# A change to a kernel

A Trainium2 kernel in raw Bass. Each change is traced through the code before it is run; then its result is given, and at the end why.

## The inputs

From the reference program:

~~~python
D_MODEL = 1024
BATCH = 1
SEQ = 512
DEPTH = 1
CHUNK = 64
N_META = 16
N_HEADS = 8
HEAD_DIM = 64
V_HEAD_DIM = 2 * HEAD_DIM
ATT_QK = N_HEADS * 2 * HEAD_DIM
ATT_V = N_HEADS * V_HEAD_DIM
CONV_CH = D_MODEL
CONV_K = 31
D_FF = 2816
FFN_CONV_K = 3
QB = 128
NEG_INF = -1e30
IN_COLS = 2 * ATT_QK + ATT_V + 2 * CONV_CH + 2 * D_MODEL
DEPTH_2 = 2
EXPAND = 2
D_MIX = EXPAND * D_MODEL
D_CONV = D_MIX // 2
D_RET = D_MIX - D_CONV
CONV_GROUPS = 8
CONV_K_2 = 3
RET_HEADS = 8
RET_HEAD_DIM = D_RET // RET_HEADS
CHUNK_2 = 128
ROPE_BASE = 10000.0
NORM_EPS = 1e-6
IN_COLS_2 = 4 * D_CONV + 4 * D_RET
_drawn_inputs = setup_inputs
def setup_inputs(seed=0):
    out = dict(first_inputs(seed))
    for name, value in second_inputs(seed + 1).items():
        if name != "x":
            out[name + "_2"] = value
    return out
def setup_inputs(seed=0):
    import zlib
    import numpy as np
    out = dict(_drawn_inputs(seed))
    spreads = {}
    factors = {'conv_ln_b': 3.718}
    for name, (base, spread) in spreads.items():
        noise = np.random.default_rng([zlib.crc32(name.encode()), seed]).standard_normal(out[name].shape)
        drawn = base * np.exp(spread * noise) if base else spread * noise
        out[name] = __import__('jax').numpy.asarray(drawn.astype(out[name].dtype))
    for name, factor in factors.items():
        out[name] = (out[name] * factor).astype(out[name].dtype)
    return out
~~~

## The kernel

This version passes the check below. Parts that the changes do not touch are left out, as marked.

~~~python
import concourse.bass as bass
from concourse import mybir
from contextlib import ExitStack
class Signal:
    def __init__(self, sem, by=1):
        self.sem, self.by = sem, by
        self.n, self.at, self.known = 0, {}, None
    def begin(self):
        self.known, self.at, self.n = self.at, {}, 0
    def up(self, *step):
        self.n += self.by
        if step:
            self.here(*step)
        return self.sem, self.by
# ... lines 15 to 23 left out
        self.eng, self.seen = eng, {}
    def wait_ge(self, *signals):
        high = {}
        for signal, value in filter(None, signals):
            high[signal] = max(high.get(signal, 0), value)
        for signal, value in high.items():
            if self.seen.get(signal, 0) < value:
                self.eng.wait_ge(signal.sem, value)
                self.seen[signal] = value
# ... lines 33 to 68 left out
):
    F = mybir.dt.float32
    R = mybir.dt.float32r
# ... lines 72 to 74 left out
    AX = mybir.AxisListType
    D = 1024
    KT = 8
    NM = 16
    T1 = 528
    TQ = 514
    Q0 = 14
    T2 = 512
    NH = 8
# ... lines 84 to 89 left out
    with ctx:
# ... lines 91 to 105 left out
        o_c = o_nlo + 8 * T1 * 4
# ... lines 107 to 132 left out
        cv = const("cv", [128, KT, 47])
        cf = const("cf", [128, 177])
# ... lines 135 to 148 left out
        CB, CLNW, CLNB, WMIX, WFFN, WFIN, PRE, POST, CW2 = 31, 32, 33, 34, 35, 36, 37, 39, 41
# ... lines 150 to 153 left out
        C = at("c", [128, KT, TQ], F, o_c)
        CLO = at("clo", [128, KT, TQ], R, o_c)
        U = at("u", [128, KT, 558], F, o_u)
        M = at("m", [128, KT, TQ], F, o_u)
        MLO = at("mlo", [128, KT, TQ], R, o_u)
        K = at("k", [128, NH, T1], F, o_k)
# ... lines 160 to 171 left out
        XHI = [at(f"xhi{i}", [128, 4, 264], R, o_v + 4224 * i) for i in range(4)]
        o_xs = (o_ga + 6144, o_q, o_q + 4224, o_ga + 1024)
        XLO, XS = [[at(f"{n}{i}", [128, 4, 264], dt, o) for i, o in enumerate(o_xs)] for n, dt in (("xlo", R), ("xs", F))]
# ... lines 175 to 181 left out
        TAPS, EARLY_SUM = at("taps", [128, 2, 2, 31], F, o_end + 512), at("early_sum", [128, 2, 2], F, o_end + 1024)
# ... lines 183 to 187 left out
        ps_h = ctx.enter_context(nc.psum_tensor("ps", [128, 4096], F))
        P = ps_h[:, :]
# ... lines 190 to 197 left out
        SHI, SLO, SF = [[at(f"{n}{i}", [128, 4, 258], dt, o_c + 32768 + 8256 * i + o) for i in range(4)]
# ... lines 199 to 207 left out
        THI = [at(f"thi{i}", [128, 4, 256], R, o_c + 8192 * i) for i in range(4)]
        TLO = [at(f"tlo{i}", [128, 4, 256], R, o_c + 8192 * i + 4096) for i in range(4)]
# ... lines 210 to 233 left out
        VTK += [temp("vtk2", [128, 4, 128]), at("vtk3", [128, 4, 128], F, o_c + 65536 - 2048)]
# ... lines 235 to 245 left out
        CAUSAL = FAR[:, 0:128].unsqueeze(1).to_broadcast([128, 4, 128])
# ... lines 247 to 285 left out
        turns = [[n != 1 or ss_ is not SEVEN for n in range(len(ss_))] for _, ss_ in plan]
# ... lines 287 to 321 left out
        before = [max((r for r in range(s) if place[r] == place[s]), default=None) for s in range(len(slots))]
        rawbuf = [u % 2 for u in range(len(plan))]
        follows = [next((v for v in range(u + 1, len(plan)) if rawbuf[v] == rawbuf[u]), None) for u in range(len(plan))]
        sevens = [u for u in range(len(plan)) if plan[u][1] is SEVEN]
# ... lines 326 to 345 left out
        class Weights:
# ... lines 347 to 359 left out
            def room(self, s):
                return before[s] is None or before[s] in self.gone
# ... lines 362 to 375 left out
            def take(self, ahead=None):
                self.taken += 1
                self.fill(self.taken + (self.far if ahead is None else ahead))
            def done(self, s=None):
                self.gone.add(next(i for i in range(len(slots)) if i not in self.gone) if s is None else s)
# ... lines 381 to 394 left out
        IN_SEVENS = [(kind, j) for j in range(1, 4) for kind in ("in_g", "in_u")] + [("in_k", j) for j in range(4)]
        def gates_in(j):
            return [K[:, 6 + c, :] for c in range(2)] if j % 2 else SG
        def in_banks(q):
            return [[0, 1, 2], [3, 4, 5]][IN_SEVENS.index(q) % 2]
# ... lines 400 to 416 left out
        CONV_AT = []
        for i in range(32):
            n = EARLY[i] if i < len(EARLY) else QUARTERS[i % 4] if i < 31 else len(conv_left)
# ... lines 420 to 425 stand in the diff
        for i in range(32):
            if i >= 2 and ORDER[(i - 2) % 4] == 3:
# ... lines 428 to 444 left out
        ROWS = [(0, 31, conv_dw_w[0]), (CB, 1, conv_dw_b), (CLNW, 1, conv_ln_w), (CLNB, 1, conv_ln_b),
# ... lines 446 to 460 left out
        RESCALE += [("sum_high", 1), ("sum_high", 2)]
        for i, j in ((1, 0), (2, 3), (0, None), (3, None)):
            RESCALE += [("sum_low", i)] + ([("sum_high", j)] if j is not None else [])
        PI_PARTS = (6.28125, 0.0019378662109375, -2.562999725341797e-06, 3.958120942115784e-09, 1.0253376273028358e-11)
        TABLES = ["float", "angle", "turns", "whole"] + [("less", c) for c in PI_PARTS] + ["bound", "sines", "wait", "square", "cosine"]
        TOKEN_SUMS = [("copy", 0), ("copy", 1), ("negative", 0)] + [("first", n) for n in range(4)] + [("third", 0), ("second", 0)] + \
# ... lines 467 to 496 left out
        T, V, A, G = [Signal(sem(f"{n}_done")) for n in ("tensor", "vector", "scalar", "gpsimd")]
# ... lines 498 to 502 left out
        QUARTER_IN, SUM_IN, THIRD_IN = [[Signal(sem(f"{n}_in{i}"), 16) for i in range(2)] for n in ("quarter", "sum", "third")]
# ... lines 504 to 520 left out
        def sums_in(l):
            return [t for i in range(4) for t in (A("th", l, i), V("tl", l, i))]
# ... lines 523 to 526 left out
        def tensor_program(eng):
# ... lines 528 to 533 left out
            def emptied(banks, *steps):
                for b in banks:
                    empty[b] = list(steps)
# ... lines 537 to 560 left out
            def tile(name, n, xh, xl, ready, evicted, x0=0, midway=None):
# ... lines 562 to 572 left out
                emptied(banks[0], evicted)
            def two_tiles(names, zd, banks, ks, xh, xl, ready):
                for i, k in enumerate(ks):
                    s = next_slot()
                    final = i == len(ks) - 1
                    products(s, k, xh, xl, ready, zd, i == 0, final, names if final else [(), ()], banks=banks)
                    T.here("gone", s)
            def seven(q, banks, hook, direct, sums, evicted):
                s0 = slot[0]
                slot[0] += 4
                (ah, al, _), (ch, cl, _), (bh, bl, _), (dh, dl, _) = [split_views(s0 + i) for i in range(4)]
                left, right = slice(0, 128), slice(128, 256)
                width = direct(0, 0)[0].shape[-1]
                o_a, o_b, o_c = [P[:, 512 * b:512 * b + width] for b in banks]
                def product(n, o, s, wh, wl, x, start, stop, *after):
                    xh, xl, ready = x
                    on.wait_ge(low_in(s), *after)
                    for k in range(4):
                        on.wait_ge(*ready[k])
                        for i, (w, m) in enumerate(((wh, xh), (wh, xl), (wl, xh))):
                            mm = eng.matmul(o, w[:, k, :], m[:, k, :], start=start and k + i == 0, stop=stop and k == 3 and i == 2,
                                            skip_group_check=True)
                    mm.then_inc(*T.up(q, n))
                product(1, o_a, s0, ah[:, 0:4, :], al[:, 0:4, :], direct(0, 0), True, True, *free(banks[0]))
                hook(0)
                product(2, o_b, s0, ah[:, 4:8, :], al[:, 4:8, :], direct(1, 0), True, True, *free(banks[1]))
                T.here("gone", s0)
                hook(1)
                product(3, o_a, s0 + 2, bh[:, :, left], bl[:, :, left], sums(0), False, True, A(q, "first"))
                hook(2)
                product(4, o_c, s0 + 1, ch, cl, sums(1), True, True, *free(banks[2]))
                T.here("gone", s0 + 1)
                hook(3)
                product(5, o_a, s0 + 2, bh[:, :, right], bl[:, :, right], sums(2), False, True, A(q, "second"))
                T.here("gone", s0 + 2)
                hook(4)
                product(6, o_c, s0 + 3, dh[:, :, left], dl[:, :, left], direct(1, 1), False, True, A(q, "fifth"))
                hook(5)
                product(7, o_a, s0 + 3, dh[:, :, right], dl[:, :, right], sums(3), False, True, A(q, "third"))
                T.here("gone", s0 + 3)
                emptied([banks[1]], V(q, "11"))
                emptied([banks[2]], V(q, "12"))
                emptied([banks[0]], A(q, "21"))
                hook(6)
            warm(4)
            on.wait_ge(FM_IN("in"), G("ident"))
            eng.transpose(P[:, 3584:3592], FM[0:KT, :], ident[0:KT, 0:KT]).then_inc(*T.up("wmix"))
            emptied([7], A("wmix"))
            def turn_x(fs, part, bank):
                c = 0
                for f in fs:
                    for t in PARTS_X[part][1]:
# ... lines 625 to 628 left out
                        if t in (2, 4):
                            turned.then_inc(*T.up(*(("turn_x", fs[0], part) if f == fs[-1] else ())))
                        if fs[0] == 0 and t < 2:
                            warm(4 if t == 0 else 2)
                        c += n
                emptied([bank], A("h", fs[0], part))
# ... lines 635 to 687 left out
            turned.then_inc(*T.up("cv"))
            emptied([2], A("cv"))
            on.wait_ge(FR_IN("in"), *free(3))
            eng.transpose(P[:, 1536:1624], FA[0:88, :], ident[0:88, 0:88])
            eng.transpose(P[:, 1624:1713], FB[0:89, :], ident[0:89, 0:89]).then_inc(*T.up("cf"))
            emptied([3], A("cf"))
            for q in IN_SEVENS:
                seven(q, in_banks(q), lambda m: None,
                      lambda r, c: (NHI[:, 4 * r:4 * r + 4, 264 * c:264 * c + 264], NLO[:, 4 * r:4 * r + 4, 264 * c:264 * c + 264],
                                    [tokens_in(4 * r + k) for k in range(4)]),
                      lambda i: (XHI[i], XLO[i], [(A("in_high", i), V("in_low", i))] * 4), None)
            T.here("keys")
            def turn_values(h):
                src, b = VT[h % 2], 2 * PAIR["turn_v", h]
                on.wait_ge(A("vt", h), *free(b, b + 1))
                for t in range(4):
# ... lines 704 to 716 left out
            for n in range(2):
                emptied([6 + n], V("tap", 6 + n, 30))
# ... lines 719 to 736 left out
            def mini_scores():
                on.wait_ge(V("mini_upper"), V("mini_lower"), *[t for h in range(NH) for t in key_in(h)], *free(6))
                for h in range(NH):
                    mm = eng.matmul(P[0:NM, MB + 4 * h:MB + 4 * h + 4], K[:, h, 0:NM], BDQ[:, h, :], start=True, stop=True)
                mm.then_inc(*T.up("mini_scores"))
                emptied([6], V("mini_var"))
            for i, (kind, f) in enumerate(GATES):
                tile(("gate", i), TQ, NHI, NLO, tokens_in, A("gate_" + kind, f), Q0, {9: ln_mean, 12: ln_var}.get(i))
# ... lines 745 to 750 left out
            def scores(i):
                h, t, nk = head(i)
                sv, c0, banks = where(i)
                for a, b in [(0, nk)] if t < 3 else [(0, NM), (NM, nk)]:
                    for m in range(2):
                        r = slice(64 * m, 64 * m + 64)
                        on.wait_ge(A("q", h), *key_in(h), *free(*banks[m]))
                        eng.matmul(sv[:, m, c0 + a:c0 + b], Q[r, h, 2 + 128 * t:130 + 128 * t], K[r, h, a:b], start=True, stop=True) \
# ... lines 759 to 783 left out
            def head_out(h, *evicted):
# ... lines 785 to 788 left out
                emptied([b], *evicted)
# ... lines 790 to 848 left out
            def mixed_in(k, part=None):
                if k == 7:
                    return [t for n in (range(2) if part is None else [part]) for t in (A("mh", 7, n), V("ml", 7, n))]
# ... lines 852 to 892 left out
                for t, n in enumerate(SIZES):
                    on.wait_ge(V("ffn_dg", t))
                    eng.matmul(places[t], ones[0:n, :], DGF[0:n, t, 0:n], start=True, stop=True).then_inc(*T.up("ffn_spread", t))
            def up_seven(j, banks):
                seven(("up", j), banks, lambda m: None,
                      lambda r, c: (NHI[:, 4 * r:4 * r + 4, SPAN[c]], NLO[:, 4 * r:4 * r + 4, SPAN[c]], [ffn_in(1)(4 * r + k) for k in range(4)]),
                      lambda i: (SHI[i], SLO[i], [(A("sum_high", i), V("sum_low", i))] * 4), None)
            for g, (ja, jb) in enumerate(GROUPS):
                for j in range(ja, jb):
                    if j == 0:
                        names = [("up", c) for c in range(2)]
                        banks = [(2 * PAIR[n], 2 * PAIR[n] + 1) for n in names]
                        two_tiles(names, [tile_dst(PAIR[n], TQ)[1] for n in names], banks, HALVES, NHI, NLO, ffn_in(g))
# ... lines 906 to 912 left out
                            tile(("up", f), TQ, NHI, NLO, ffn_in(g), A("zr", f) if g else V("zr", f))
# ... lines 914 to 917 left out
                            tile(("up", f), TQ, NHI, NLO, ffn_in(g), A("zr", f) if g else V("zr", f))
# ... lines 919 to 955 left out
                    emptied([b + 1], A("r_final"))
            def ret_seven(l, q, banks, hook):
                ready = ret_in(l)
                seven(q, banks, hook,
                      lambda r, c: (NHI[:, 4 * r:4 * r + 4, TWO[c]], NLO[:, 4 * r:4 * r + 4, TWO[c]], [ready(4 * r + k) for k in range(4)]),
                      lambda i: (THI[i], TLO[i], [(A("th", l, i), V("tl", l, i))] * 4), None)
            def add_scores(l, p, c):
                z1, z2 = 512 * R0, 512 * R1
                on.wait_ge(V("rot", l, p, "k", c), V("rot", l, p, "q", c), *free(R0))
                for n in range(4):
                    x = slice(128 * n, 128 * n + 128)
# ... lines 967 to 1097 left out
            for l in range(2):
                T.here("layer", l)
                for p in range(4):
# ... lines 1101 to 1120 left out
                    for name, bb, ks in (("v", bv, 2), ("z", bz, 4)):
                        if name == "v" and p % 2 or name == "z" and p:
                            continue
                        width = 1024 // ks
                        for k in range(KT):
# ... lines 1126 to 1130 left out
                            for i, (x_, w_) in enumerate(((NHI, hi), (NLO, hi), (NHI, lo))):
                                for t in range(4):
# ... lines 1133 to 1135 left out
                                    mm = eng.matmul(P[:, 512 * b:512 * b + width], x_[:, k, 128 * t:128 * t + 128], w_[:, k % ks, :],
# ... lines 1137 to 1152 left out
                    for n, kind in enumerate("xcbz"):
# ... lines 1154 to 1170 left out
                        else:
                            ret_seven(l, ("conv_" + kind, l, p), sets[3 + n], hook)
# ... lines 1173 to 1193 left out
        def scalar_program(eng):
            on = On(eng)
            side, beats = Side(), Beats()
            def high(s):
# ... lines 1198 to 1201 left out
                if before[s] is not None:
# ... lines 1203 to 1212 left out
            sd_read = [None]
            def tick(n):
# ... lines 1215 to 1221 stand in the diff
                d11, d12 = dst[0][:, 0:width], dst[0][:, width:2 * width]
                d21, d22 = dst[1][:, 0:width], dst[1][:, width:2 * width]
                w.fill(s0 + 1)
                on.wait_ge(T(q, 1), *first_free)
                eng.activation(d11, o_a, ACT.Copy).then_inc(*A.up(q, "first"))
                hook(0)
                w.done(s0)
                hook(1)
                w.fill(s0 + 3)
                on.wait_ge(T(q, 3))
                eng.activation(d12, o_a, ACT.Copy).then_inc(*A.up(q, "second"))
                hook(2)
                w.fill(s0 + 2)
                w.done(s0 + 1)
                on.wait_ge(T(q, 4), *second_free)
                eng.activation(d22, o_c, ACT.Copy).then_inc(*A.up(q, "fifth"))
# ... lines 1238 to 1244 stand in the diff
                w.done(s0 + 3)
                on.wait_ge(T(q, 7), V(q, "22"))
                eng.activation(d21, o_a, ACT.Copy, scale=-1.0).then_inc(*A.up(q, "21"))
                hook(6)
# ... lines 1249 to 1258 left out
            def put_x(fs, part, bank):
                x, n = PARTS_X[part][0], len(fs)
                z = P[:, 512 * bank:512 * bank + n * (x.stop - x.start)].rearrange("p (f c) -> p f c", f=n)
                on.wait_ge(T("turn_x", fs[0], part))
                eng.activation(H[:, fs[0]:fs[0] + n, x], z, ACT.Copy).then_inc(*A.up("h", fs[0], part))
# ... lines 1264 to 1327 left out
            def gate_sigmoid(j, c):
# ... lines 1329 to 1332 left out
                eng.activation(gates_in(j)[c], gates_in(j)[c] if j else tile_dst(c, T1)[0], ACT.Sigmoid).then_inc(*A.up("sg", j, c))
            def high_sum(i):
                on.wait_ge(*[V("in_sum", n) for n in range(4)])
                eng.activation(XHI[i], XS[i], ACT.Copy, scale=-1.0 if i == 0 else 1.0).then_inc(*A.up("in_high", i))
# ... lines 1337 to 1341 left out
            on.wait_ge(T("cv"))
            eng.activation(cv.rearrange("p k r -> p (k r)"), P[:, 1024:1024 + 376], ACT.Copy).then_inc(*A.up("cv"))
            on.wait_ge(T("cf"))
            eng.activation(cf, P[:, 1536:1536 + 177], ACT.Copy).then_inc(*A.up("cf"))
            for q in IN_SEVENS:
                kind, j = q
                n = 2 * j
                def hook(m):
                    if q == IN_SEVENS[0] and m < 2:
                        high_sum(2 + m)
                    if kind == "in_u" and m == 0:
                        for c in range(2):
# ... lines 1354 to 1362 stand in the diff
                eng.activation(V_[:, 1:5, 128 * h:128 * h + 128], P[:, b:b + 512].rearrange("p (t c) -> p t c", t=4), ACT.Copy) \
                    .then_inc(*A.up("v", h))
                on.wait_ge(T("turn_vm", h), G("meta"))
# ... lines 1366 to 1382 left out
            def ln_square(f):
                on.wait_ge(V("centre", f), f > 1 and V("squares", f - 2))
                eng.activation(SQ[f % 2], C[:, f, :], ACT.Square).then_inc(*A.up("ln_square", f))
            for i, (kind, f) in enumerate(GATES):
                w.take()
                w.done()
                z = tile_dst(PAIR["gate", i], TQ)[0]
                on.wait_ge(T("gate", i))
                if kind == "c":
                    on.wait_ge(V("tap", f, 30))
                    eng.activation(M[:, f, :], z, ACT.Sigmoid).then_inc(*A.up("gate_c", f))
                else:
                    on.wait_ge(A("ln_spread") if f > 5 else T("var", 4) if f == 5 else None)
                    eng.activation(GA[:, f, :], z, ACT.Sigmoid).then_inc(*A.up("gate_a", f))
                if i == 9:
                    for g in range(5):
# ... lines 1399 to 1402 left out
                elif i == 13:
                    on.wait_ge(T("ln_spread", 4))
                    eng.activation(LNR, z3, ACT.Copy).then_inc(*A.up("ln_spread"))
                    for g in range(KT):
                        on.wait_ge(V("ln_scaled", g))
                        eng.activation(C[:, g, :], C[:, g, :], ACT.Silu, bias=cv[:, g, CLNB:CLNB + 1]).then_inc(*A.up("silu", g))
# ... lines 1409 to 1411 left out
            def ln_split(fs):
                for f in fs:
                    if f < KT:
                        on.wait_ge(A("silu", f), T("gate", 15))
                        eng.activation(NHI[:, f, 0:TQ], C[:, f, :], ACT.Copy).then_inc(*A.up("ch", f))
# ... lines 1417 to 1524 left out
            def ffn_token(f):
                on.wait_ge(V("out", f), A("cv"), A("cf"))
                eng.activation(NHI[:, f, 0:TQ], H[:, f, Q0:T1], ACT.Copy, scale=cv[:, f, WFFN:WFFN + 1]).then_inc(*A.up("nh", f, False))
# ... lines 1528 to 1543 left out
            def evicted(f):
# ... lines 1545 to 1548 left out
            def up_taps(f, step_after=False):
# ... lines 1550 to 1554 left out
                on.wait_ge(*evicted(f), A("cv"), A("cf"), b is not None and V("f", b if b >= NFF else b + NFF))
                eng.activation(y, z, ACT.Identity, bias=cf[:, 132 + f:133 + f], scale=cf[:, f:f + 1]).then_inc(*A.up("tap", f))
# ... lines 1557 to 1571 left out
            def up_out(f, scaled, carry=False):
                n, b = YBUF[f], y_before[f]
                if scaled:
                    on.wait_ge(T("up", f), b is not None and V("taps", b))
                    eng.activation(ZR[n][:, 0:TQ], tile_dst(PAIR["up", f], TQ)[0], ACT.Copy).then_inc(*A.up("zr", f))
# ... lines 1577 to 1598 left out
            def rescale():
                for what, f in RESCALE:
# ... lines 1601 to 1603 left out
                    elif what == "sum_high":
                        on.wait_ge(*[V("token_sum", i) for i in range(4)])
                        eng.activation(SHI[f], SF[f], ACT.Copy, scale=-1.0 if f == 0 else 1.0).then_inc(*A.up("sum_high", f))
# ... lines 1607 to 1698 left out
            def token_sums(l):
                for what, n in TOKEN_SUMS:
# ... lines 1701 to 1706 left out
                    elif what == "high":
                        on.wait_ge(V("t2", l), *[V("t4", l, i) for i in range(4)] if n in (0, 3) else
                                   [V("t1", l, 3)] if n == 1 else [V("t3", l)])
                        eng.activation(THI[n], TF[n], ACT.Copy, scale=-1.0 if n == 0 else 1.0).then_inc(*A.up("th", l, n))
# ... lines 1711 to 1724 left out
            def mix_out():
                def early():
# ... lines 1727 to 1776 left out
            def out_keep(f, n, z, x):
                on.wait_ge(A("square_mix", f, n))
                eng.activation(OX[:, f, x], z, ACT.Copy, scale=cv[:, f, POST:POST + 1]).then_inc(*A.up("ox", f, n))
# ... lines 1780 to 1823 left out
            for l in range(2):
# ... lines 1825 to 1914 left out
                def conv_unit(p, kind):
# ... lines 1916 to 1928 left out
                    elif kind == "z":
# ... lines 1930 to 1944 left out
                for p in range(4):
# ... lines 1946 to 2007 left out
                    for n, kind in enumerate("xcbz"):
                        if kind == "x":
                            dst, frees = XA, [[xa_free[c] or T("rb", l)] + ([T("r_final")] if l == 0 and not xa_free[c] else []) for c in range(2)]
                        elif kind == "b":
                            dst, frees = [MXF[:, 2 * p + c, :] for c in range(2)], [sums_in(l)] * 2
                        else:
                            if kind == "z" or (l, p, kind) == (1, 0, "c"):
# ... lines 2015 to 2017 left out
                            if pa_free[0] is None and l == 0:
# ... lines 2019 to 2046 left out
                        ret_seven(("conv_" + kind, l, p), dst, sets[3 + n], frees, hook)
                        side.add(conv_unit(p, kind))
# ... lines 2049 to 2068 left out
        def vector_program(eng):
            on = On(eng)
            side, beats = Side(), Beats()
            def low(s):
# ... lines 2073 to 2077 left out
                eng.tensor_tensor(lo, raw, hi.bitcast(F), ALU.subtract).then_inc(*V.up("lo", s))
# ... lines 2079 to 2113 left out
            def newton(step, o, v, a, *after):
                on.wait_ge(*after)
                eng.reciprocal(o, a).then_inc(*V.up())
                on.wait_ge(V.now())
                eng.scalar_tensor_tensor(a, o, -0.5, o, ALU.mult, ALU.mult).then_inc(*V.up())
                on.wait_ge(V.now())
# ... lines 2120 to 2126 stand in the diff
                d11, d12 = dst[0][:, 0:width], dst[0][:, width:2 * width]
                d21, d22 = dst[1][:, 0:width], dst[1][:, width:2 * width]
                w.fill(s0 + 1)
                hook(0)
                w.done(s0)
                on.wait_ge(T(q, 2), A(q, "first"))
                eng.tensor_tensor(d11, o_b, d11, ALU.add).then_inc(*V.up(q, "11"))
                hook(1)
                w.fill(s0 + 3)
                hook(2)
                w.fill(s0 + 2)
                w.done(s0 + 1)
# ... lines 2139 to 2145 stand in the diff
                eng.tensor_tensor(d12, o_c, d12, ALU.add).then_inc(*V.up(q, "12"))
                hook(5)
                w.done(s0 + 3)
                hook(6)
# ... lines 2150 to 2168 left out
            def low_x(f, part):
                x = PARTS_X[part][0]
                on.wait_ge(A("xh", part, f))
                eng.tensor_tensor(NLO[:, f, x], NX[:, f, x], NHI[:, f, x].bitcast(F), ALU.subtract).then_inc(*V.up("xl", part, f))
            xq = [[NX[:, 4 * r:4 * r + 4, 264 * c:264 * c + 264] for c in range(2)] for r in range(2)]
            IN_SUMS = {1: (xq[0][0], xq[0][1], ALU.subtract), 0: (XS[1], xq[1][1], ALU.add), 2: (xq[1][1], xq[0][1], ALU.subtract),
                       3: (XS[0], xq[1][0], ALU.subtract)}
# ... lines 2176 to 2181 left out
            def low_sum(i):
                on.wait_ge(A("in_high", i))
                if i == 0:
                    eng.scalar_tensor_tensor(XLO[0], XS[0], -1.0, XHI[0].bitcast(F), ALU.mult, ALU.subtract).then_inc(*V.up("in_low", 0))
                else:
                    eng.tensor_tensor(XLO[i], XS[i], XHI[i].bitcast(F), ALU.subtract).then_inc(*V.up("in_low", i))
# ... lines 2188 to 2236 left out
            w.done()
            w.fill(7)
# ... lines 2239 to 2255 stand in the diff
                        z = bank_dst(6 + f % 2)[0]
                        if tap == 0:
                            on.wait_ge(V("u", f), A("cv"), A("cf"), V("tap", f - 2, 30) if j else V("u", 1))
                            eng.tensor_scalar(z, src, c, cv[:, f, CB:CB + 1], ALU.mult, ALU.add).then_inc(*V.up("tap", f, 0))
                        else:
                            on.wait_ge(V("tap", f, tap - 1))
# ... lines 2262 to 2267 stand in the diff
                        eng.tensor_tensor(LNS, C[:, 0, :], C[:, 1, :], ALU.add).then_inc(*V.up("sum", 1))
                    elif f > 1:
                        on.wait_ge(V("sum", f - 1), V("tap", f, 30), V("early", f // 2))
                        eng.tensor_tensor(LNS, LNS, C[:, f, :], ALU.add).then_inc(*V.up("sum", f))
                    yield
            def gated(j):
                for c in range(2):
                    z = U[:, 2 * j + c, 30:558] if j else tile_dst(2 + c, T1)[0]
                    if j:
                        on.wait_ge(*halves_of(("in_u", j), c))
# ... lines 2278 to 2280 left out
                    eng.tensor_tensor(U[:, 2 * j + c, 30:558], z, gates_in(j)[c], ALU.mult).then_inc(*V.up("u", 2 * j + c))
                side.add(conv_steps(j))
            for q in IN_SEVENS:
                kind, j = q
                dst = {"in_g": gates_in(j), "in_u": [U[:, 2 * j + c, 30:558] for c in range(2)], "in_k": [K[:, 2 * j + c, :] for c in range(2)]}[kind]
                def hook(m):
# ... lines 2287 to 2289 left out
                    if m < 2:
                        low_sum(2 + m)
# ... lines 2292 to 2298 stand in the diff
                w.take()
                w.done()
                side.run(8)
            for i in range(2):
# ... lines 2303 to 2305 left out
                eng.tensor_reduce(na[:, i:i + 1], LAM[:, 2 * i, :], AX.X, ALU.add).then_inc(*V.up("lambda", i))
            on.wait_ge(A("lambda"))
            eng.tensor_tensor(neglam, nx[:, 1:2], nx[:, 0:1], ALU.subtract).then_inc(*V.up())
            on.wait_ge(V.now())
            eng.tensor_scalar(neglam, neglam, -LAM_INIT, None, ALU.add).then_inc(*V.up("neglam"))
            on.wait_ge(A("cv"), A("cf"))
            eng.tensor_scalar(wsub, cf[:, 176:177], 1.0 - LAM_INIT, None, ALU.mult).then_inc(*V.up("wsub"))
            def ln_centre(fs):
                for f in fs:
                    if f < KT:
                        on.wait_ge(T("mean"), V("tap", f, 30))
                        eng.tensor_tensor(C[:, f, :], C[:, f, :], z3, ALU.subtract).then_inc(*V.up("centre", f))
# ... lines 2318 to 2330 left out
            for i in range(16):
# ... lines 2332 to 2346 left out
                elif i == 13:
# ... lines 2348 to 2351 left out
                    for f in range(KT):
                        on.wait_ge(A("ln_spread"), V("centre", f))
                        eng.scalar_tensor_tensor(C[:, f, :], C[:, f, :], cv[:, f, CLNW:CLNW + 1], LNR, ALU.mult, ALU.mult) \
                            .then_inc(*V.up("ln_scaled", f))
            def ln_split(fs):
                for f in fs:
                    g = f - 1
                    if g >= 0:
                        on.wait_ge(A("ch", g))
                        eng.tensor_tensor(CLO[:, g, :], C[:, g, :], NHI[:, g, 0:TQ].bitcast(F), ALU.subtract).then_inc(*V.up("cl", g))
# ... lines 2362 to 2365 left out
            def highest(i):
# ... lines 2367 to 2373 left out
                eng.tensor_reduce(ast[:, i % 8, 0:2], sv[:, :, c0:c0 + nk], AX.X, ALU.max, negate=True).then_inc(*V.up("max", i))
# ... lines 2375 to 2404 left out
            def head_split(h):
                on.wait_ge(A("mh", h))
                eng.tensor_tensor(MLO[:, h, :], M[:, h, :], MHI[:, h, 0:TQ].bitcast(F), ALU.subtract).then_inc(*V.up("ml", h))
# ... lines 2408 to 2411 left out
            def mini(i):
                if i == 0:
                    on.wait_ge(T("mini_turned"))
                    eng.tensor_reduce(nx[0:32, 0:1], P[0:32, MB + 64:MB + 80], AX.X, ALU.max, negate=True).then_inc(*V.up("mini_max"))
# ... lines 2416 to 2508 left out
            for n, x in enumerate(cuts):
                on.wait_ge(A("mh", 7, n))
                eng.tensor_tensor(MLO[:, 7, x], M[:, 7, x], MHI[:, 7, x].bitcast(F), ALU.subtract).then_inc(*V.up("ml", 7, n))
# ... lines 2512 to 2514 left out
            def ffn_token(f):
# ... lines 2516 to 2519 left out
                eng.scalar_tensor_tensor(NLO[:, f, 0:TQ], H[:, f, Q0:T1], cv[:, f, WFFN:WFFN + 1], NHI[:, f, 0:TQ].bitcast(F),
                                         ALU.mult, ALU.subtract).then_inc(*V.up("nl", f, False))
# ... lines 2522 to 2534 left out
            on.wait_ge(A("cv"), A("cf"))
            eng.tensor_tensor(wfp, cv[:, :, WFIN], cv[:, :, PRE], ALU.mult).then_inc(*V.up())
            eng.tensor_tensor(wf2, cv[:, :, WFIN], cv[:, :, WFIN], ALU.mult).then_inc(*V.up("wfp"))
# ... lines 2538 to 2558 left out
            def up_rest(f):
# ... lines 2560 to 2564 left out
                on.wait_ge(A("tap", f))
                eng.scalar_tensor_tensor(y, z[1], cf[:, 44 + f:45 + f], y, ALU.mult, ALU.add).then_inc(*V.up())
                on.wait_ge(V.now())
                eng.scalar_tensor_tensor(y, z[2], cf[:, 88 + f:89 + f], y, ALU.mult, ALU.add).then_inc(*V.up("taps", f))
# ... lines 2569 to 2575 left out
                if f >= NFF:
                    on.wait_ge(A("ah", f))
                    eng.tensor_tensor(ALO[:, jl, :], AF[:, jl, :], AHI[:, jl, :].bitcast(F), ALU.subtract).then_inc(*V.up("al", f))
                yield False
            def up_out(f, scaled, carry=False):
                n, b = YBUF[f], y_before[f]
                if not scaled:
                    on.wait_ge(T("up", f), A("ffn_spread"), b is not None and V("taps", b))
                    eng.tensor_tensor(ZR[n][:, 0:TQ], tile_dst(PAIR["up", f], TQ)[0], rbc[:, 0:TQ], ALU.mult).then_inc(*V.up("zr", f))
# ... lines 2585 to 2605 left out
            def rescale():
                x = [[NF[:, 4 * r:4 * r + 4, SPAN[c]] for c in range(2)] for r in range(2)]
                sums = {1: (x[0][0], x[0][1], ALU.subtract, ("scaled", 3)), 2: (x[1][1], x[0][1], ALU.subtract, ("scaled", 7)),
                        0: (SF[1], x[1][1], ALU.add, ("token_sum", 1)), 3: (SF[0], x[1][0], ALU.subtract, ("token_sum", 0))}
                for what, f in RESCALE:
# ... lines 2611 to 2618 left out
                    elif what == "low":
                        on.wait_ge(A("nh", f, True), *[V("token_sum", i) for i in range(4)])
                        eng.tensor_tensor(NLO[:, f, 0:TQ], NF[:, f, 0:TQ], NHI[:, f, 0:TQ].bitcast(F), ALU.subtract).then_inc(*V.up("nl", f, True))
                    elif what == "sum_low":
                        on.wait_ge(A("sum_high", f))
                        if f == 0:
                            eng.scalar_tensor_tensor(SLO[0], SF[0], -1.0, SHI[0].bitcast(F), ALU.mult, ALU.subtract).then_inc(*V.up("sum_low", 0))
                        else:
                            eng.tensor_tensor(SLO[f], SF[f], SHI[f].bitcast(F), ALU.subtract).then_inc(*V.up("sum_low", f))
# ... lines 2628 to 2768 left out
            def token_sums(l):
# ... lines 2770 to 2773 left out
                for what, n in TOKEN_SUMS:
                    if what == "negative":
                        on.wait_ge(V("wfp"), region)
                        eng.tensor_scalar(nst[:, 8:12], cv[:, 4:8, PRE + 1] if l else wfp[:, 4:8], -1.0, None, ALU.mult).then_inc(*V.up("t_neg", l))
# ... lines 2778 to 2781 left out
                    elif what == "third":
                        on.wait_ge(*[A("xw", l, 1, i) for i in range(4)], region)
                        eng.tensor_tensor(TF[2], XW[1], XW[0], ALU.subtract).then_inc(*V.up("t3", l))
# ... lines 2785 to 2791 left out
                    elif what == "low":
                        on.wait_ge(A("th", l, n))
                        if n == 0:
                            eng.scalar_tensor_tensor(TLO[0], TF[0], -1.0, THI[0].bitcast(F), ALU.mult, ALU.subtract).then_inc(*V.up("tl", l, 0))
                        else:
                            eng.tensor_tensor(TLO[n], TF[n], THI[n].bitcast(F), ALU.subtract).then_inc(*V.up("tl", l, n))
                    yield
            def mix_low(l, *ks):
                for k in ks:
                    on.wait_ge(A("mixh", l, k))
                    eng.tensor_tensor(MXL[:, k, :], MXF[:, k, :], MXH[:, k, :].bitcast(F), ALU.subtract).then_inc(*V.up("mixl", l, k))
            def mix_out():
                def early():
# ... lines 2805 to 3167 left out
        def gpsimd_program(eng):
# ... lines 3169 to 3183 left out
            def low(s):
                hi, lo, raw = split_views(s)
                on.wait_ge(A("hi", s))
                eng.tensor_tensor(lo, raw, hi.bitcast(F), ALU.subtract).then_inc(*G.up("lo", s))
# ... lines 3188 to 3190 left out
            on.wait_ge(T("cf"))
            eng.memset(U[:, :, 0:30], 0.0).then_inc(*G.up("pad"))
# ... lines 3193 to 3219 left out
        def sync_program(eng):
# ... lines 3221 to 3241 left out
            for n, src in enumerate((lambda_q1, lambda_k1, lambda_q2, lambda_k2)):
                eng.dma_start(LAM[:, n, :], src.to_broadcast([128, 64])).then_inc(*LAM_IN.up())
# ... lines 3244 to 3253 left out
            for s, (u, box, final) in enumerate(slots):
                if s == slots.index((first_ffn + 1, BY_COL[0], False)):
                    on.wait_ge(V("nl", 7, False))
                    eng.dma_start(TI, positions_2[0].unsqueeze(0).to_broadcast([128, T2])).then_inc(*POS_IN.up("in"))
# ... lines 3258 to 3260 left out
                elif s == len(slots) - 14:
                    on.wait_ge(T("mixed_all"))
                    eng.dma_start(PBC, post_norm_2[1:2, :].to_broadcast([128, D])).then_inc(*PBC_IN.up("in"))
# ... lines 3264 to 3335 left out
~~~

## The check

Each version is built for the chip and then run in the instruction-level simulator with its race detector on. The run must end, and the outputs must be finite and agree with the reference within bounds. A version can fail by a data race, a semaphore race, a deadlock, NaN or inf, wrong values, a read of memory that it has not written, or a refusal by the build. The simulator fills memory that was never written with NaN and refuses most reads of bytes that still belong to an earlier tile.

## Change 1, to the kernel above

~~~diff
--- before.py
+++ after.py
@@ -420,6 +420,9 @@
             CONV_AT.append(conv_left[:n])
             conv_left = conv_left[n:]
         SPARE, spare_turn = {}, [0]
+        def third_at(q):
+            b = in_banks(q)[0]
+            return P[:, 512 * b:512 * b + 1536].rearrange("p (g c) -> p g c", g=3)[:, 0:3:2, 264:396]
         def spare_bank(i, *name):
             spare_turn[0] += i > 6
             SPARE[name] = 5 + spare_turn[0] % (2 if i < 32 and any(CONV_AT[i:]) else 3)
@@ -1215,7 +1218,7 @@
                 beats.tick()
                 w.prep()
                 side.run(n)
-            def seven(q, dst, banks, first_free, second_free, hook, width=256):
+            def seven(q, dst, banks, first_free, second_free, hook, width=256, third=None):
                 s0 = w.taken
                 w.taken += 4
                 o_a, _, o_c = [P[:, 512 * b:512 * b + width] for b in banks]
@@ -1238,7 +1241,10 @@
                 hook(3)
                 w.done(s0 + 2)
                 on.wait_ge(T(q, 5))
-                eng.activation(d21, o_a, ACT.Copy).then_inc(*A.up(q, "third"))
+                if third is None:
+                    eng.activation(d21, o_a, ACT.Copy).then_inc(*A.up(q, "third"))
+                else:
+                    eng.activation(third, o_a.rearrange("p (g c) -> p g c", g=2), ACT.Copy).then_inc(*A.up(q, "third"))
                 hook(4)
                 w.fill(s0 + 4)
                 hook(5)
@@ -1354,9 +1360,9 @@
                             gate_sigmoid(j, c)
                     tick(1)
                 if kind == "in_g":
-                    seven(q, gates_in(j), in_banks(q), *[(V("u", n - 4 + c),) if j > 1 else () for c in range(2)], hook, width=264)
+                    seven(q, gates_in(j), in_banks(q), *[(V("u", n - 4 + c),) if j > 1 else () for c in range(2)], hook, width=264, third=third_at(q))
                 else:
-                    seven(q, [U[:, n + c, 30:558] if kind == "in_u" else K[:, n + c, :] for c in range(2)], in_banks(q), (), (), hook, width=264)
+                    seven(q, [U[:, n + c, 30:558] if kind == "in_u" else K[:, n + c, :] for c in range(2)], in_banks(q), (), (), hook, width=264, third=third_at(q))
             def turn_values(h):
                 b = 1024 * PAIR["turn_v", h]
                 on.wait_ge(T("turn_v", h))
@@ -2120,7 +2126,7 @@
                 eng.tensor_tensor(a, a, v, ALU.mult).then_inc(*V.up())
                 on.wait_ge(V.now())
                 eng.scalar_tensor_tensor(o, a, 1.5, o, ALU.add, ALU.mult).then_inc(*V.up(*step))
-            def seven(q, dst, banks, hook, width=256):
+            def seven(q, dst, banks, hook, width=256, third=None):
                 s0 = w.taken
                 w.taken += 4
                 _, o_b, o_c = [P[:, 512 * b:512 * b + width] for b in banks]
@@ -2139,7 +2145,11 @@
                 hook(3)
                 w.done(s0 + 2)
                 on.wait_ge(A(q, "fifth"), A(q, "third"))
-                eng.scalar_tensor_tensor(d22, d22, -1.0, d21, ALU.mult, ALU.subtract).then_inc(*V.up(q, "22"))
+                if third is None:
+                    eng.scalar_tensor_tensor(d22, d22, -1.0, d21, ALU.mult, ALU.subtract).then_inc(*V.up(q, "22"))
+                else:
+                    d = d22.rearrange("p (g c) -> p g c", g=2)
+                    eng.scalar_tensor_tensor(d, d, -1.0, third, ALU.mult, ALU.subtract).then_inc(*V.up(q, "22"))
                 hook(4)
                 w.fill(s0 + 4)
                 on.wait_ge(T(q, 6), A(q, "second"))
@@ -2239,17 +2249,6 @@
             low_sum(1)
             def conv_steps(j):
                 fs, early = slice(2 * j, 2 * j + 2), [U[:, 2 * j:2 * j + 2, 14 + e:45 + e] for e in range(2)]
-                for e in range(2):
-                    on.wait_ge(V("u", 2 * j + 1), A("cv"), A("cf"), j and V("early", j - 1))
-                    eng.tensor_tensor(TAPS[:, :, e, :], early[e], cv[:, fs, 0:31], ALU.mult).then_inc(*V.up("early_taps", j, e))
-                yield
-                on.wait_ge(V("early_taps", j, 0), V("early_taps", j, 1))
-                eng.tensor_reduce(EARLY_SUM, TAPS, AX.X, ALU.add).then_inc(*V.up("early_sum", j))
-                yield
-                on.wait_ge(V("early_sum", j))
-                eng.tensor_tensor(C[:, fs, 0:2], EARLY_SUM, cv[:, fs, CB:CB + 1].to_broadcast([128, 2, 2]), ALU.add) \
-                    .then_inc(*V.up("early", j))
-                yield
                 for tap in range(31):
                     for f in (2 * j, 2 * j + 1):
                         src, c = U[:, f, 16 + tap:16 + tap + T2], cv[:, f, tap:tap + 1]
@@ -2262,6 +2261,17 @@
                             eng.scalar_tensor_tensor(z if tap < 30 else C[:, f, 2:TQ], src, c, z, ALU.mult, ALU.add) \
                                 .then_inc(*V.up("tap", f, tap))
                         yield
+                for e in range(2):
+                    on.wait_ge(V("u", 2 * j + 1), A("cv"), A("cf"), j and V("early", j - 1))
+                    eng.tensor_tensor(TAPS[:, :, e, :], early[e], cv[:, fs, 0:31], ALU.mult).then_inc(*V.up("early_taps", j, e))
+                yield
+                on.wait_ge(V("early_taps", j, 0), V("early_taps", j, 1))
+                eng.tensor_reduce(EARLY_SUM, TAPS, AX.X, ALU.add).then_inc(*V.up("early_sum", j))
+                yield
+                on.wait_ge(V("early_sum", j))
+                eng.tensor_tensor(C[:, fs, 0:2], EARLY_SUM, cv[:, fs, CB:CB + 1].to_broadcast([128, 2, 2]), ALU.add) \
+                    .then_inc(*V.up("early", j))
+                yield
                 for f in (2 * j, 2 * j + 1):
                     if f == 1:
                         on.wait_ge(V("tap", 0, 30), V("tap", 1, 30), V("early", 0))
@@ -2292,7 +2302,7 @@
                     elif m == 2:
                         gated(0)
                     w.prep()
-                seven(q, dst, in_banks(q), hook, width=264)
+                seven(q, dst, in_banks(q), hook, width=264, third=third_at(q))
                 if kind == "in_u":
                     gated(j)
             for _ in range(2 * NH):
~~~

### Trace

1. The diff, hunk by hunk.
- `third_at(q)`: a PSUM view of banks b and b+2, columns 264:396 of each, where b is `in_banks(q)[0]`.
- Scalar `seven`: new argument `third`. The "third" copy of `o_a` goes to that view instead of `d21`.
- Scalar calls for `in_g`, `in_u` and `in_k` pass `third_at(q)`.
- Vector `seven`: "22" reads `third` from PSUM instead of `d21`.
- `conv_steps`: the block for `early_taps`, `early_sum` and `early` (U, TAPS, EARLY_SUM, `C[:, fs, 0:2]`) moves from before the 31 taps to after them.
- The vector call passes `third_at(q)`.

2. Shapes of the view. `in_banks` gives [0,1,2] or [3,4,5]. For b=0 the slice is columns 0:1536, as [128,3,512], and `0:3:2` picks banks 0 and 2, giving [128,2,132]. For b=3 it is 1536:3072, picking banks 3 and 5. `o_a` has width 264, which splits into 2 × 132. `d22` has 264 columns: `dst[1][:, width:2 * width]` of 528, split the same way. The matmul outputs hold columns 0:264, so 264:396 is disjoint and inside the 512-column bank. Shapes and bounds close.

3. Operand legality. The activation reads PSUM and writes fp32 PSUM. The Trainium skill's PSUM page allows ScalarE a 4-byte write there. "22" takes `d22` from SBUF (K, U or SG) and `third` from PSUM, so it has one PSUM tensor input, within the limit of one for VectorE. The output is SBUF. No refusal follows.

4. Is the data in the view preserved until it is read? Product 1 has start=True on bank a, product 4 has start=True on bank c. Both precede T(q,5), which "third" waits for. Products 6 and 7 have start=False and write only columns 0:264. A start would clear bits, not bytes, anyway. "22" waits `A(q, "third")`, so the bytes are written before the read. Values are right where accesses do not collide.

5. Is `d21` still needed before "21"? Its first write is now "21", after `on.wait_ge(T(q, 7), V(q, "22"))`. `second_free` was waited for at "fifth", earlier on the same queue. That closes.

6. Who else uses bank c while "third" writes it? Scalar order is "fifth", `w.done(s0 + 2)`, `on.wait_ge(T(q, 5))`, then "third", writing banks a and c. Tensor order is product 5 into `o_a`, then `product(6, o_c, ..., A(q, "fifth"))`. Product 6 waits for `low_in(s0 + 3)`, its direct inputs and "fifth". It has no wait for "third".
Take the first trip, q=("in_g",1): banks 0,1,2. Product 5 ends and raises T. Scalar starts writing bank 0 and bank 2, columns 264:396. TensorE may start product 6 into bank 2, columns 0:264, at once. Both cover all 128 partitions, so the same bank and quadrants are written by two engines.

7. Might another wait order step 6? T(q,6) is awaited by vector "12", not by the scalar before "third". Product 6 does not depend on "22" or on "third"; the first wait for "third" is at product 7. Inputs of `direct(1, 1)` are NHI and NLO tokens, unrelated. `low_in(s0 + 3)` concerns weights: scalar's hooks before "third" call `w.prep()`, which can split them there. So nothing printed orders the pair. Disjoint columns do not help: the skill's PSUM page states that a TensorE write and a ScalarE access to one bank × quadrant collide even at different addresses, and asks for guarding by bank. The old code wrote `d21` in SBUF and only read bank a, which product 6 does not touch; this conflict is new.

8. Second pair. Vector "22" waits for `A(q, "fifth"), A(q, "third")` and reads banks a and c. Product 7 into `o_a` waits `A(q, "third")` and `sums(3)`, not "22". So product 7 writes bank a while VectorE reads bank a, columns 264:396. Product 6 into bank c is not ordered with "22" either: the wait for T(q,6) comes after "22", at "12". The middle trip ("in_u",2) uses banks 3,4,5 or 0,1,2 with the same order, and the last trip ("in_k",3) likewise.

9. Does reuse by the next seven hold? Bank a is freed by `A(q, "21")`, which waits for "22". Bank c is freed by "12", after "22" in vector order, with a semaphore value counting it. That closes; the conflict lies inside a single seven.

10. `conv_steps` moved. `early_taps` waits for "u", then `early_sum`, then `early`, each with its own wait. `sum` still waits `V("tap", f, 30), V("early", f // 2)`, emitted before it. `C[:, fs, 0:2]` and `C[:, f, 2:TQ]` are disjoint. For j=3, `j and V("early", j - 1)` needs `early` 2, emitted by the prior generator if `Side` runs them in order; its body is left out. TAPS is rewritten only after `early` j-1. No deadlock appears.

11. Readers of U are now later. `gate_c` writes `M[:, f, :]`, which overlays U at `o_u`, after only `V("tap", f, 30)`. M[7] is elements 3598:4112. The early reads of U[7] cover 3920:3952, inside it. Formerly these reads preceded tap 0, so tap 30 covered them; now `early_taps` for j=3 follows tap (7,30). The direct wait no longer protects the read. Whether a wait through `T("gate", 11)` orders it anyway depends on left-out lines, so this remains a possible race of the same class.

12. Weighing. The bank conflicts of steps 6 and 8 arise in every input seven, first in ("in_g",1), and do not depend on left-out ordering: product 6 against "third" in bank c, then product 7 against "22" in bank a. The U/M overlay race is possible and later. Values would be finite and right if the conflicts went unnoticed. The forecast is a data race in the form of a PSUM bank conflict.

Verdict before the run: it fails with a data race (chance of passing: 10 in 100).

### Result

The version failed with a data race.

~~~text
PsumBankConflict: PSUM bank conflict (core 0): Activation WRITE(ps) and the earlier PE WRITE(ps) both use PSUM bank 2, partitions 0-31, and nothing orders them: the earlier instruction is PE instruction #338 and engine Activation is only synchronized with PE instructions through #326.
Prior Instruction I-627 :  PE Matmult out=[dt.float32@ps_set+1024:[[4096, 128], [1, 264]]] in=[dt.float32r@nhi_83_set+3960:[[4224, 128], [1, 264]], dt.float32r@wlo1_56_set+768:[[1024, 128], [1, 128]]] start_tensor_calc=False stop_tensor_calc=True tile_size=(128, 128) tile_position=(0, 0)  update:S[tensor_done]++1
Current Instruction I-18898 : ACT Activation wait:S[tensor_done]>=93 out=[dt.float32@ps_set+264:[[4096, 128], [1024, 2], [1, 132]]] in=[dt.float32@ps_set:[[4096, 128], [1, 264]], 0, 1, 0] func=ActivationFunctionType.Copy  update:S[scalar_done]++1
~~~

## Trying a fix

Step 6 found it. PE #338 is product 6's last matmul of ("in_g", 1), into bank 2; I-18898 is "third", which knows PE only through #326, product 5's last. Waiting for "22" before product 6 also closes step 8; step 11's U read needs an `early` wait at `gate_c`.

~~~diff
--- before.py
+++ after.py
@@ -610,5 +610,6 @@
                 T.here("gone", s0 + 2)
                 hook(4)
-                product(6, o_c, s0 + 3, dh[:, :, left], dl[:, :, left], direct(1, 1), False, True, A(q, "fifth"))
+                product(6, o_c, s0 + 3, dh[:, :, left], dl[:, :, left], direct(1, 1), False, True, A(q, "fifth"),
+                        q in IN_SEVENS and V(q, "22"))
                 hook(5)
                 product(7, o_a, s0 + 3, dh[:, :, right], dl[:, :, right], sums(3), False, True, A(q, "third"))
@@ -1396,5 +1397,5 @@
                 on.wait_ge(T("gate", i))
                 if kind == "c":
-                    on.wait_ge(V("tap", f, 30))
+                    on.wait_ge(V("tap", f, 30), V("early", f // 2))
                     eng.activation(M[:, f, :], z, ACT.Sigmoid).then_inc(*A.up("gate_c", f))
                 else:
~~~

"22" waits for "third", so waiting for "22" puts products 6 and 7 after both accesses to the extra columns. "22" needs only products up to 5, and the input sevens have empty tensor hooks, so no cycle is visible there. The `early` wait protects U from M. The risks are a left-out user of TAPS or EARLY_SUM that relied on the old order, and a hidden vector wait before `early`. Both look small. Chance of passing: 82 in 100.

The patched version passed the check.

The run confirms that the new order passes the check; it was not run on a chip. The patch cures the fault: "22" follows "third", so `V(q, "22")` puts products 6 and 7 after both. It gives up the overlap of product 6 with "third" and "22". The cause says that step 11's read "needs" the `early` wait; that rests on left-out lines, and no run tested that hunk alone.

## Why change 1 failed

The deciding rule is in the message and in the Trainium skill's PSUM page: two engines in one bank × quadrant must be ordered, even at disjoint columns. That page measured `PSUM_COLLISION` and mostly dropped ScalarE writes. Before the change "third" wrote `d21` in SBUF and only read bank a, which product 6 leaves alone. After "fifth", no wait holds product 6 back until "third" is done, so a chip would likely be harmed (not run).

The trace in hindsight. The forecast was right. Step 6 decided it, and step 7 looked at the other possible orderings. Recounted: `[:, 0:3:2, 264:396]` gives 2 × 132 columns; M[7] is 3598:4112; the early reads of U[7] cover 3920:3952. Step 8 left the banks of ("in_u", 2) open; its index is 3, so they are 3, 4, 5. Its pairs with "22" are not in the message, but the printed waits support them, and the wait for "22" before product 6 orders them. Steps 7 and 11 leaned on left-out lines. Step 12 says that the values would be right if the conflicts went unnoticed. That holds only where the accesses do not collide, since on a chip a colliding ScalarE write is mostly dropped. The results do not settle step 11's overlay doubt. The patched version adds `V("early", f // 2)` before `gate_c`, so it does not have that fault.

To carry over. When an intermediate moves from SBUF into spare columns of a PSUM bank, list every matmul, read and write in the same bank and 32-partition quadrants that may run beside its write or its reads, and require that waits order each pair on different engines, directly or through others, disjoint columns or not.
